# A change to a kernel

A Trainium2 kernel in Tile. Each change is traced through the code before it is run; then its result is given, and at the end why.

## The inputs

From the reference program:

~~~python
D_MODEL = 1024
BATCH = 1
SEQ = 512
DEPTH = 1
CHUNK = 64
D_MIX = D_MODEL
D_RNN = D_MIX // 2
RNN_BLOCKS = 8
RNN_BLOCK = D_RNN // RNN_BLOCKS
CONV_WIDTH = 4
RG_C = 8.0
N_HEADS = 8
HEAD_DIM = 64
D_ATTN = N_HEADS * HEAD_DIM
IDX_HEADS = 8
IDX_DIM = 64
TOPK_KEYS_MAX = 256
Q_BLOCK = 128
N_EXPERTS = 32
TOPK_EXPERTS = 4
D_FF = D_MODEL
SWIGLU_ALPHA = 1.702
SWIGLU_LIMIT = 7.0
MOE_BLOCK = 256
EPS = 1e-6
IN_SPLITS = [D_RNN, D_RNN, D_ATTN, D_ATTN, D_ATTN, IDX_HEADS * IDX_DIM, IDX_DIM, IDX_HEADS]
D_IN = sum(IN_SPLITS)
kernel_name = "hybrid_rglru_dsa_moe_adaln"
_drawn_inputs = setup_inputs
def setup_inputs(seed: int = 0) -> dict:
    key = jax.random.key(seed)
    ks = jax.random.split(key, 26)
    f32 = jnp.float32
    L = DEPTH
    def nrm(k, shape, scale):
        return jax.random.normal(k, shape, f32) * scale
    a_c = jax.random.uniform(ks[12], (L, D_RNN), f32, 0.81, 0.998)
    sig = a_c ** (1.0 / RG_C)
    return {
        "x": nrm(ks[0], (BATCH, SEQ, D_MODEL), 1.0),
        "c": nrm(ks[1], (BATCH, D_MODEL), 1.0),
        "w_ada": nrm(ks[2], (L, D_MODEL, 6 * D_MODEL), 0.5 * D_MODEL ** -0.5),
        "b_ada": nrm(ks[3], (L, 6 * D_MODEL), 0.02),
        "norm1_g": 1.0 + nrm(ks[4], (L, D_MODEL), 0.02),
        "w_in": nrm(ks[5], (L, D_MODEL, D_IN), D_MODEL ** -0.5),
        "conv_w": nrm(ks[6], (L, CONV_WIDTH, D_RNN), CONV_WIDTH ** -0.5),
        "conv_b": nrm(ks[7], (L, D_RNN), 0.02),
        "w_rg_a": nrm(ks[8], (L, RNN_BLOCKS, RNN_BLOCK, RNN_BLOCK), RNN_BLOCK ** -0.5),
        "b_rg_a": nrm(ks[9], (L, D_RNN), 0.02),
        "w_rg_x": nrm(ks[10], (L, RNN_BLOCKS, RNN_BLOCK, RNN_BLOCK), RNN_BLOCK ** -0.5),
        "b_rg_x": nrm(ks[11], (L, D_RNN), 0.02),
        "lru_lambda": jnp.log(sig) - jnp.log1p(-sig),
        "q_norm_g": 1.0 + nrm(ks[13], (L, HEAD_DIM), 0.02),
        "k_norm_g": 1.0 + nrm(ks[14], (L, HEAD_DIM), 0.02),
        "kidx_norm_g": 1.0 + nrm(ks[15], (L, IDX_DIM), 0.02),
        "rg_out_g": 1.0 + nrm(ks[16], (L, D_RNN), 0.02),
        "attn_out_g": 1.0 + nrm(ks[17], (L, D_ATTN), 0.02),
        "w_out": nrm(ks[18], (L, D_MIX, D_MODEL), D_MIX ** -0.5),
        "norm2_g": 1.0 + nrm(ks[19], (L, D_MODEL), 0.02),
        "w_router": nrm(ks[20], (L, D_MODEL, N_EXPERTS), D_MODEL ** -0.5),
        "b_router": nrm(ks[21], (L, N_EXPERTS), 0.01),
        "w1": nrm(ks[22], (L, N_EXPERTS, D_MODEL, 2 * D_FF), D_MODEL ** -0.5),
        "b1": nrm(ks[23], (L, N_EXPERTS, 2 * D_FF), 0.02),
        "w2": nrm(ks[24], (L, N_EXPERTS, D_FF, D_MODEL), D_FF ** -0.5),
        "b2": nrm(ks[25], (L, N_EXPERTS, D_MODEL), 0.02),
    }
def setup_inputs(seed=0):
    import zlib
    import numpy as np
    out = dict(_drawn_inputs(seed))
    spreads = {}
    factors = {'norm1_g': 3.487,
     'conv_b': 3.69,
     'b_rg_a': 8.0,
     'b_rg_x': 8.0,
     'q_norm_g': 8.0,
     'k_norm_g': 8.0,
     'kidx_norm_g': 4.812,
     'rg_out_g': 8.0,
     'attn_out_g': 8.0,
     'norm2_g': 3.954,
     'b_router': 7.618,
     'b1': 8.0,
     'b2': 43.744}
    for name, (base, spread) in spreads.items():
        noise = np.random.default_rng([zlib.crc32(name.encode()), seed]).standard_normal(out[name].shape)
        drawn = base * np.exp(spread * noise) if base else spread * noise
        out[name] = __import__('jax').numpy.asarray(drawn.astype(out[name].dtype))
    for name, factor in factors.items():
        out[name] = (out[name] * factor).astype(out[name].dtype)
    return out
~~~

## The kernel

This version passes the check below.

~~~python
from contextlib import ExitStack
import concourse.bass as bass
import concourse.tile as tile
from concourse import mybir
from concourse._compat import with_exitstack
F32 = mybir.dt.float32
F32R = mybir.dt.float32r
BF = mybir.dt.bfloat16
I32 = mybir.dt.int32
AF = mybir.ActivationFunctionType
OP = mybir.AluOpType
AX = mybir.AxisListType
PSUM = bass.MemoryType.PSUM
DRAM = bass.MemoryType.DRAM
S, D, H, HD, E, FF = 512, 1024, 8, 64, 32, 1024
NT = S // 128
KD = D // 128
EPS = 1e-6
NEG = -1.0e30
GONE = -3.0e38
LIMIT = 7.0
GLU_MAX = 6.9999532
CAP = 128
ARENA = 191
SLOT = 16
MAGIC = float(0x5F1FFFF9)
def at(ap, off, dims):
    return bass.AP(tensor=ap.tensor, offset=ap.offset + off, ap=dims)
@with_exitstack
def layer(ctx, tc, x, c, w_ada, b_ada, norm1_g, w_in, conv_w, conv_b, w_rg_a, b_rg_a, w_rg_x, b_rg_x,
          lru_lambda, q_norm_g, k_norm_g, kidx_norm_g, rg_out_g, attn_out_g, w_out, norm2_g,
          w_router, b_router, w1, b1, w2, b2, out, dbg=None):
    nc = tc.nc
    V, A, T, G = nc.vector, nc.scalar, nc.tensor, nc.gpsimd
    dbg = dbg or {}
    def dump(name, t):
        if name in dbg:
            nc.gpsimd.dma_start(dbg[name], t)
    const = ctx.enter_context(tc.tile_pool(name="const", bufs=1))
    dram = ctx.enter_context(tc.tile_pool(name="dram", bufs=1, space=DRAM))
    psp = ctx.enter_context(tc.tile_pool(name="psp", bufs=1, space=PSUM))
    base = (nc.sbuf_usable_end - ARENA * 1024) // 1024 * 1024
    views = {}
    h2_d = dram.tile([S, D], F32, name="h2_d")
    mod_d = dram.tile([4, D], F32, name="mod_d")
    out_rows = out[0]
    bk = [psp.tile([128, 512], F32, name=f"bank{i}") for i in range(8)]
    turn = {}
    def bank(*which):
        n = turn[which] = turn.get(which, -1) + 1
        return bk[which[n % len(which)]]
    def mem(kb, *shape, dt=F32):
        n = 1
        for d in shape:
            n *= d
        key = (kb, n, dt)
        if key not in views:
            assert kb * 1024 % 32 == 0 and kb * 1024 + n * (2 if dt == BF else 4) <= ARENA * 1024
            views[key] = nc.alloc_sbuf_tensor_at(f"mem{len(views)}", [128, n], dt, offset=base + int(kb * 1024)).ap()
        v = views[key]
        if len(shape) > 1:
            names = "abcd"[:len(shape)]
            v = v.rearrange(f"p ({' '.join(names)}) -> p {' '.join(names)}", **dict(zip(names, shape)))
        return v
    def pair(kb, blocks, n, per, src):
        step = per * n / 256
        raw = [mem(kb + step * j, per, n) for j in range(blocks // per)]
        for j, t in enumerate(raw):
            src(t, slice(j * per, j * per + per))
        return raw, [mem(kb + step * j, per, n, dt=F32R) for j in range(blocks // per)]
    R = [SLOT * i for i in range(7)]
    hh, hl = mem(R[5], KD, S, dt=F32R), mem(R[6], KD, S, dt=F32R)
    qiT = mem(R[3], H, S, dt=F32R)
    zq, zk = mem(R[3], NT, 512), mem(R[3] + 8, NT, 512)
    yR, yT = mem(R[4], 4, S), mem(R[4] + 8, 4, S)
    zv = mem(112, NT, 512)
    kiwi = mem(120, NT, HD + H)
    whi_at = (121.125, 131.375)
    wrt, cs32 = mem(139.375, KD, E), mem(140.375, KD, 32)
    xn = mem(141.625, NT, D)
    xr_gx = mem(141.625, 8, S + 3)
    xrp, gx = xr_gx[:, 0:4, :], xr_gx[:, 4:8, 0:S]
    kih, kil = mem(157.75, S, dt=F32R), mem(159.75, S, dt=F32R)
    kds = mem(161.75, S)
    rls = [mem(165.75 + 2 * j, S) for j in range(2)]
    masks = mem(169.75, 1280)
    mask = [masks[:, 64 * i * (i + 1):64 * (i + 1) * (i + 2)] for i in range(NT)]
    kh = mem(141.625, H, S, dt=F32R)
    kl = mem(161.75, 4, S, dt=F32R)
    qT = mem(174.75, H, S, dt=F32R)
    Ps = [mem(121.125 + 2 * j, S) for j in range(4)]
    PTs = [mem(129.125 + 2 * j, 4, 128) for j in range(4)]
    part = mem(R[6], NT, D)
    g1r, A2r, sh2r, h2 = [mem(R[0] + 4 * j, D) for j in range(4)]
    sqB = mem(137.125, 4, 128)
    x2T = mem(157.75, KD, 128)
    jp = mem(187, 128, dt=I32)
    G.iota(jp, pattern=[[1, 128]], base=0, channel_multiplier=-1)
    ident = const.tile([128, 128], F32)
    V.tensor_scalar(ident, jp, 0.0, None, op0=OP.is_equal)
    later = const.tile([128, 128], BF)
    V.tensor_scalar(later, jp, 0.0, None, op0=OP.is_gt)
    onesb = const.tile([128, 128], BF)
    V.memset(onesb, 1.0)
    ones = const.tile([128, 1], F32)
    V.memset(ones, 1.0)
    slots = const.tile([128, 128], BF)
    G.iota(slots, pattern=[[1, 128]], base=0, channel_multiplier=0, allow_small_or_imprecise_dtypes=True)
    pcol = const.tile([128, 1], F32)
    G.iota(pcol, pattern=[[0, 1]], base=0, channel_multiplier=1, allow_small_or_imprecise_dtypes=True)
    fold = const.tile([128, E], F32)
    V.tensor_add(fold, ident[:, 0:32], ident[:, 32:64])
    V.tensor_add(fold, fold, ident[:, 64:96])
    V.tensor_add(fold, fold, ident[:, 96:128])
    g2r = const.tile([128, D], F32)
    def rstd_of(ss, n, name, t=None):
        if t is None:
            t = const.tile([128, 3, ss.shape[-1]], F32, name=name)
        v, y, q = t[:, 0], t[:, 1], t[:, 2]
        V.tensor_scalar(v, ss, 1.0 / n, EPS, op0=OP.mult, op1=OP.add)
        yi = y.bitcast(I32)
        V.tensor_scalar(yi, v.bitcast(I32), 1, None, op0=OP.logical_shift_right)
        V.tensor_scalar(yi, yi, -1.0, MAGIC, op0=OP.mult, op1=OP.add)
        for a, b in ((0.703952253, 0.703952253 * 2.38924456), (0.5, 1.5), (0.5, 1.5)):
            V.scalar_tensor_tensor(q, y, -a, v, op0=OP.mult, op1=OP.mult)
            V.tensor_mul(q, q, y)
            V.scalar_tensor_tensor(y, q, b, y, op0=OP.add, op1=OP.mult)
        return y
    def hilo(hi, lo, src, sub=None):
        A.copy(hi, src)
        (sub or V).tensor_sub(lo, src, hi)
    def mm3(p, ah, al, bh, bl, k, n):
        T.matmul(p, ah, bh, start=(k == 0), stop=False)
        T.matmul(p, al, bh, start=False, stop=False)
        T.matmul(p, ah, bl, start=False, stop=(k == n - 1))
    nc.sync.dma_start(xn, x[0].rearrange("(i p) d -> p i d", p=128))
    cc = const.tile([128, KD], F32)
    nc.scalar.dma_start(cc, at(c, 0, [[KD, 128], [1, KD]]))
    bcols = const.tile([128, 3, KD], F32)
    nc.scalar.dma_start(bcols[:, 0, :], at(b_ada, D, [[KD, 128], [1, KD]]))
    nc.scalar.dma_start(bcols[:, 1, :], at(b_ada, 0, [[KD, 128], [1, KD]]))
    nc.scalar.dma_start(bcols[:, 2, :], at(norm1_g, 0, [[KD, 128], [1, KD]]))
    wa_v = w_ada[0].rearrange("(p k) n -> p k n", k=KD)
    wi_v = w_in[0].rearrange("(p k) n -> p k n", k=KD)
    ada = [mem(R[3 + j], 4, D) for j in range(4)]
    def load_ada(v, k, n):
        t = ada[2 * (1 - v) + k // 4]
        nc.sync.dma_start(t[:, k % 4:k % 4 + n], wa_v[:, k:k + n, v * D:(v + 1) * D])
    load_ada(1, 0, 4)
    load_ada(1, 4, 4)
    load_ada(0, 0, 4)
    sv = mem(188, 128)[0:43]
    r0 = 0
    for src, n in ((conv_w, 16), (conv_b, 4), (b_rg_a, 4), (b_rg_x, 4), (lru_lambda, 4), (rg_out_g, 4), (attn_out_g, 4)):
        nc.scalar.dma_start(sv[r0:r0 + n, :], at(src, 0, [[128, n], [1, 128]]))
        r0 += n
    for src in (q_norm_g, k_norm_g, kidx_norm_g):
        nc.scalar.dma_start(sv[r0:r0 + 1, :], at(src, 0, [[0, 1], [0, 2], [1, 64]]))
        r0 += 1
    def load_vki(t, ks):
        nc.sync.dma_start(t[:, :, 0:256], wi_v[:, ks, 2304:2560])
        nc.sync.dma_start(t[:, :, 256:328], wi_v[:, ks, 3072:3144])
    def load_in(kb, c0, n=512):
        return pair(kb, KD, n, 2, lambda t, ks: nc.sync.dma_start(t, wi_v[:, ks, c0:c0 + n]))
    def part_of(t, a, b):
        return [v[:, :, a:b] for v in t[0]], [v[:, :, a:b] for v in t[1]]
    ss = const.tile([128, NT], F32)
    for i in range(NT):
        A.activation(mem(R[0] + 4 * i, D), xn[:, i, :], AF.Square, accum_out=ss[:, i:i + 1])
    w_vki = pair(R[2], KD, 328, 2, load_vki)
    for k in range(4, 8):
        load_ada(0, k, 1)
    w_qi = load_in(R[0], 2560)
    w_xr = load_in(R[1], 0)
    cs = const.tile([128, KD], F32)
    A.activation(cs, cc, AF.Tanh, scale=0.5)
    V.scalar_tensor_tensor(cs, cs, 1.0, cc, op0=OP.add, op1=OP.mult)
    V.tensor_scalar(cs32, cs[:, :, None].to_broadcast([128, KD, 32]), 0.5, None, op0=OP.mult)
    svt = const.tile([128, 43], F32)
    p0 = bank(7)
    T.transpose(p0[:, :43], sv, ident[:43, :43])
    V.tensor_copy(svt, p0[:, :43])
    V.tensor_scalar(svt[:, 20:28], svt[:, 20:28], 0.5, None, op0=OP.mult)
    cw = lambda j, b: svt[:, j * 4 + b:j * 4 + b + 1]
    cb = lambda b: svt[:, 16 + b:17 + b]
    bra = lambda b: svt[:, 20 + b:21 + b]
    brx = lambda b: svt[:, 24 + b:25 + b]
    grg = lambda b: svt[:, 32 + b:33 + b]
    gat = lambda b: svt[:, 36 + b:37 + b]
    gq, gk, gki = svt[:, 40:41], svt[:, 41:42], svt[:, 42:43]
    coef = const.tile([128, 4], F32)
    A.activation(coef, svt[:, 28:32], AF.Exp, scale=-1.0)
    A.activation(coef, coef, AF.Ln, bias=1.0)
    V.tensor_scalar(coef, coef, -4.0, None, op0=OP.mult)
    rs1 = rstd_of(ss, D, "rs1")
    for i in range(NT):
        V.tensor_scalar(xn[:, i, :], xn[:, i, :], rs1[:, i:i + 1], None, op0=OP.mult)
    pa = bank(6)
    for k in range(KD):
        for g in range(4):
            t = ada[2 * (g // 2) + k // 4][:, k % 4, :].rearrange("q (p j) -> q j p", j=KD)
            T.matmul(pa[32 * g:32 * g + 32, :], cs32[:, k, :], t[:, 4 * (g % 2):4 * (g % 2) + 4, :],
                     start=(k == 0), stop=(k == KD - 1))
    ada1 = mem(184.75, 512)
    V.tensor_copy(ada1, pa)
    pt = bank(7).rearrange("p (j m) -> p j m", j=4)
    for j in range(4):
        T.transpose(pt[:, j, :], ada1[:, j * 128:(j + 1) * 128], ident)
    A1 = const.tile([128, KD], F32)
    B1 = const.tile([128, KD], F32)
    for o, b, m in ((A1, 0, 0), (B1, 1, 64)):
        V.tensor_add(o.rearrange("p (g j) -> p g j", g=2), pt[:, :, m:m + 64:32].rearrange("p j g -> p g j"),
                     bcols[:, b, :].rearrange("p (g j) -> p g j", g=2))
    V.scalar_tensor_tensor(A1, A1, 1.0, bcols[:, 2, :], op0=OP.add, op1=OP.mult)
    for k in range(KD):
        p = bank(2, 3)
        for i in range(NT):
            T.transpose(p[:, i * 128:(i + 1) * 128], xn[:, i, k::KD], ident)
        h = mem(176.75 + 2 * (k % 4), S)
        V.tensor_scalar(h, p, A1[:, k:k + 1], B1[:, k:k + 1], op0=OP.mult, op1=OP.add)
        A.activation(hh[:, k, :], p, AF.Identity, scale=A1[:, k:k + 1], bias=B1[:, k:k + 1])
        (G if k % 2 else V).tensor_sub(hl[:, k, :], h, hh[:, k, :])
    npiece = [0]
    def split_in(raw, low, sub=None):
        npiece[0] += 1
        hi = mem(whi_at[(npiece[0] + 1) % 2], KD, raw[0].shape[2], dt=F32R)
        for q in range(4):
            hilo(hi[:, 2 * q:2 * q + 2], low[q], raw[q], sub)
        return hi, lambda k: low[k // 2][:, k % 2]
    def tok_piece(t, evac, sub=None):
        n = t[0][0].shape[2]
        hi, lo = split_in(*t, sub)
        for i in range(NT):
            p = bank(0, 1)
            sl = slice(i * 128, (i + 1) * 128)
            for k in range(KD):
                mm3(p[:, :n], hh[:, k, sl], hl[:, k, sl], hi[:, k, :], lo(k), k, KD)
            evac(i, p)
    def ch_piece(t, evac, b0, sub=None):
        hi, lo = split_in(*t, sub)
        for b in range(2):
            p = bank(0, 1)
            sl = slice(b * 128, (b + 1) * 128)
            for k in range(KD):
                mm3(p, hi[:, k, sl], lo(k)[:, sl], hh[:, k, :], hl[:, k, :], k, KD)
            evac(b0 + b, p)
    def halves(piece, t, evac, sub=None):
        for a in range(2):
            piece(part_of(t, 256 * a, 256 * a + 256), *evac(a), sub)
    def ev_vki(i, p):
        A.copy(zv[:, i, 256:512], p[:, 0:256])
        A.copy(kiwi[:, i, :], p[:, 256:328])
    def ev_tok(z, c0):
        return lambda i, p: A.copy(z[:, i, c0:c0 + 256], p[:, :256])
    def ev_qi(b, p):
        a, o = 2 * b, 2 * b + 1
        A.copy(qiT[0:64, a, :], p[0:64])
        V.tensor_sub(qiT[64:128, a, :], p[0:64], qiT[0:64, a, :])
        A.copy(qiT[64:128, o, :], p[64:128])
        V.tensor_sub(qiT[0:64, o, :], p[64:128], qiT[64:128, o, :])
    def ev_xr(b, p):
        A.copy(xrp[:, b, 3:], p)
    def ev_xg(b, p):
        A.activation(gx[:, b, :], p, AF.Gelu_apprx_tanh)
    hi, lo = split_in(*w_vki)
    ps = [bk[j] for j in (0, 1, 4, 5)]
    for k in range(KD):
        for i in range(NT):
            sl = slice(i * 128, (i + 1) * 128)
            mm3(ps[i][:, :328], hh[:, k, sl], hl[:, k, sl], hi[:, k, :], lo(k), k, KD)
    for i in range(NT):
        ev_vki(i, ps[i])
    halves(ch_piece, w_qi, lambda a: (ev_qi, 2 * a))
    ssk = const.tile([128, NT], F32)
    for i in range(NT):
        A.activation(rls[0][:, 0:HD], kiwi[:, i, 0:HD], AF.Square, accum_out=ssk[:, i:i + 1])
    rki = rstd_of(ssk, HD, "rki")
    p = bank(4, 5)
    for i in range(NT):
        kd = kds.rearrange("p (i a d) -> p i a d", i=NT, a=2)[:, i]
        V.tensor_scalar(kd, kiwi[:, i, None, 0:HD].to_broadcast([128, 2, HD]), rki[:, i:i + 1], None, op0=OP.mult)
        T.transpose(p[:, i * 128:(i + 1) * 128], kd.rearrange("p a b -> p (a b)"), ident)
    A.activation(kih, p, AF.Copy, scale=gki)
    V.scalar_tensor_tensor(kil, p, gki, kih, op0=OP.mult, op1=OP.subtract)
    wis = const.tile([128, NT, H], F32)
    V.tensor_scalar(wis, kiwi[:, :, HD:], float(8 ** -0.5), None, op0=OP.mult)
    rl_n = [0]
    def scores(i):
        n = 128 * (i + 1)
        sc = mask[i]
        for h in range(H):
            p = bank(2, 3)
            q = qiT[:, h, i * 128:(i + 1) * 128]
            T.matmul(p[:, :n], q, kih[:, :n], start=True, stop=False)
            T.matmul(p[:, :n], q, kil[:, :n], start=False, stop=True)
            rl_n[0] += 1
            rl = rls[rl_n[0] % 2]
            A.activation(rl[:, :n], p[:, :n], AF.Relu, scale=float(HD ** -0.5))
            if h == 0:
                V.tensor_scalar(sc[:, :n], rl[:, :n], wis[:, i, 0:1], None, op0=OP.mult)
            else:
                V.scalar_tensor_tensor(sc[:, :n], rl[:, :n], wis[:, i, h:h + 1], sc[:, :n], op0=OP.mult, op1=OP.add)
        V.memset(sc[0:64, n - 64:n], NEG)
    m8s = [[const.tile([128, 8], F32, name=f"m8{i}{j}") for j in range(2)] for i in range(NT)]
    def select(i, r):
        sc, m8 = mask[i], m8s[i][r % 2]
        V.max(m8, sc)
        V.match_replace(sc, m8, sc, GONE)
        if r == 15:
            V.tensor_scalar(sc, sc, 0.5 * GONE, NEG, op0=OP.is_gt, op1=OP.mult)
    V.memset(mask[0], 0.0)
    V.memset(mask[0][0:64, 64:128], NEG)
    bd = mem(R[4] + 8, 2, 4, 128)
    def load_bd():
        G.memset(bd, 0.0)
        for g, w in enumerate((w_rg_a, w_rg_x)):
            for s in range(2):
                nc.scalar.dma_start(bd[s * 64:(s + 1) * 64, g, :, s * 64:(s + 1) * 64],
                                    w[0, s::2].rearrange("b i j -> i b j"))
    def rg_in(b):
        o = 174.75 + 8 * (b % 2)
        u, m, a2, ti = [mem(o + 2 * j, S) for j in range(4)]
        a = xrp[:, b, 3:]
        A.activation(u, xrp[:, b, 0:S], AF.Identity, scale=cw(0, b), bias=cb(b))
        for j in range(1, 4):
            V.scalar_tensor_tensor(u, xrp[:, b, j:j + S], cw(j, b), u, op0=OP.mult, op1=OP.add)
        for g, bias, t in ((0, bra(b), m), (1, brx(b), ti)):
            p = bank(4, 5)
            T.matmul(p, bd[:, g, b, :], u, start=True, stop=True)
            A.activation(t, p, AF.Tanh, scale=0.5, bias=bias)
        A.activation(a, m, AF.Exp, scale=coef[:, b:b + 1], bias=coef[:, b:b + 1])
        A.activation(m, m, AF.Tanh, scale=coef[:, b:b + 1], bias=coef[:, b:b + 1])
        A.activation(a2, a, AF.Square)
        V.scalar_tensor_tensor(m, a2, 1.0, m, op0=OP.add, op1=OP.mult)
        V.scalar_tensor_tensor(u, ti, 1.0, u, op0=OP.add, op1=OP.mult)
    def rg_out(b):
        o = 174.75 + 8 * (b % 2)
        u, m = mem(o, S), mem(o + 2, S)
        G.tensor_mul(u, u, m)
        V.tensor_tensor_scan(yR[:, b, :], xrp[:, b, 3:], u, 0.0, OP.mult, OP.add)
    def rg(b0):
        for b in (b0, b0 + 1):
            rg_in(b)
        for b in (b0, b0 + 1):
            m = mem(174.75 + 8 * (b % 2) + 2, S)
            A.activation(m, m, AF.Sqrt, scale=-0.25)
        for b in (b0, b0 + 1):
            rg_out(b)
    for i in range(1, NT):
        scores(i)
    nld = [0]
    def modulate(st):
        va, vb = ((2, 4), (3, 5))[st]
        brow, rowf, n2row = [mem(R[4] + 2 * j, 512) for j in range(3)]
        for u, v in enumerate((va, vb)):
            nc.sync.dma_start(brow[64 * u:64 * u + 64, :], at(b_ada, v * D, [[512, 2], [0, 32], [1, 512]]))
        if st == 0:
            nc.sync.dma_start(n2row[64:128, :], at(norm2_g, 0, [[512, 2], [0, 32], [1, 512]]))
        p = bank(7)
        for k in range(KD):
            for g in range(4):
                v = (va, vb)[g // 2]
                nld[0] += 1
                t = mem((161.75, 163.75, 129.125)[nld[0] % 3], 512)
                nc.sync.dma_start(t, wa_v[:, k, v * D + 512 * (g % 2):v * D + 512 * (g % 2) + 512])
                T.matmul(p[32 * g:32 * g + 32, :], cs32[:, k, :], t, start=(k == 0), stop=(k == KD - 1))
        V.tensor_add(rowf, p, brow)
        if st == 0:
            V.scalar_tensor_tensor(rowf[64:128, :], rowf[64:128, :], 1.0, n2row[64:128, :], op0=OP.add, op1=OP.mult)
        nc.sync.dma_start(mod_d[2 * st:2 * st + 2, :].rearrange("v (h n) -> (v h) n", h=2), rowf[0:128:32, :])
    modulate(0)
    for r in range(16):
        select(1, r)
    G.memset(xrp[:, :, 0:3], 0.0)
    load_bd()
    w_xg = load_in(R[2], 512)
    halves(ch_piece, w_xr, lambda a: (ev_xr, 2 * a), G)
    w_k = load_in(R[0], 1536)
    modulate(1)
    rg(0)
    halves(ch_piece, w_xg, lambda a: (ev_xg, 2 * a), G)
    rg(2)
    brt = const.tile([128, E], F32)
    nc.scalar.dma_start(brt, at(b_router, 0, [[0, 128], [1, E]]))
    nc.scalar.dma_start(wrt, w_router[0].rearrange("(p k) e -> p k e", k=KD))
    b1h = const.tile([128, FF], F32R)
    b1f = mem(174.75, FF)
    for q in range(2):
        for s in range(2):
            nc.scalar.dma_start(b1f[64 * q + 32 * s:64 * q + 32 * s + 32], b1[0, :, q * FF:(q + 1) * FF])
    b1o = b1f.rearrange("p (f two) -> p f two", two=2)[:, :, 1]
    V.tensor_scalar(b1o, b1o, 1.0, None, op0=OP.add)
    A.copy(b1h, b1f)
    for q in range(2):
        s = slice(64 * q + 32, 64 * q + 64)
        V.tensor_sub(b1h[s], b1f[s], b1h[s])
    w_q = load_in(R[1], 1024)
    dump("gx", gx)
    dump("xr", xrp)
    for b in range(4):
        G.tensor_mul(yR[:, b, :], gx[:, b, :], yR[:, b, :])
    dump("yR", yR)
    def norm_heads(z, name, kb, tmp):
        sa = const.tile([128, NT * H], F32, name="sa" + name)
        for i in range(NT):
            sq = tmp[i % 2].rearrange("p (h d) -> p h d", h=H)
            A.activation(sq, z[:, i].rearrange("p (h d) -> p h d", h=H), AF.Square)
            V.reduce_sum(sa[:, i * H:(i + 1) * H], sq, axis=AX.X)
        return rstd_of(sa, HD, name, mem(kb, 3, NT * H)).rearrange("p (i h) -> p i h", i=NT)
    def prep_k(pr, r):
        k2 = mem(R[4] + 8 + 4 * (pr % 2), NT, 2, 2, HD)
        for i in range(NT):
            z = zk[:, i, pr * 128:(pr + 1) * 128].rearrange("p (h d) -> p h d", h=2)
            (G if i % 2 else V).tensor_mul(k2[:, i], z[:, :, None, :].to_broadcast([128, 2, 2, HD]),
                         r[:, i, 2 * pr:2 * pr + 2, None, None].to_broadcast([128, 2, 2, HD]))
        for s in range(2):
            a = slice(64 * s, 64 * s + 64)
            p = bank(4, 5)
            for i in range(NT):
                T.transpose(p[:, i * 128:(i + 1) * 128], k2[:, i, s].rearrange("p a d -> p (a d)"), ident)
            A.activation(kh[:, 2 * pr + s, :], p, AF.Copy, scale=gk)
            V.scalar_tensor_tensor(kl[a, pr, :], p[a], gk[a], kh[a, 2 * pr + s, :], op0=OP.mult, op1=OP.subtract)
    def prep_q(pr):
        p = bank(4, 5)
        for i in range(NT):
            T.transpose(p[:, i * 128:(i + 1) * 128], zq[:, i, pr * 128:(pr + 1) * 128], ident)
        for s in range(2):
            a, b = slice(64 * s, 64 * s + 64), slice(64 - 64 * s, 128 - 64 * s)
            h = 2 * pr + s
            A.activation(qT[a, h, :], p[a], AF.Copy, scale=gq[a])
            V.scalar_tensor_tensor(qT[b, h, :], p[a], gq[a], qT[a, h, :], op0=OP.mult, op1=OP.subtract)
    halves(tok_piece, w_k, lambda a: (ev_tok(zk, 256 * a),), G)
    rk = norm_heads(zk, "k", 157.75, rls)
    for pr in range(4):
        prep_k(pr, rk)
    w_v = load_in(R[2], 2048, 256)
    halves(tok_piece, w_q, lambda a: (ev_tok(zq, 256 * a),), G)
    rq = norm_heads(zq, "q", 159.25, [mem(174.75 + 2 * j, S) for j in range(2)])
    for i in range(NT):
        z = zq[:, i].rearrange("p (h d) -> p h d", h=H)
        (G if i % 2 else V).tensor_mul(z, z, rq[:, i, :, None].to_broadcast([128, H, HD]))
    for pr in range(4):
        prep_q(pr)
    tok_piece(w_v, ev_tok(zv, 0), G)
    wo_v = w_out[0].rearrange("(b p) n -> p b n", p=128)
    wo = [pair(R[a], 4, D, 1, lambda t, bs, a=a: nc.sync.dma_start(t, wo_v[:, 4 * a + bs.start:4 * a + bs.stop]))
          for a in range(2)]
    natt = [0]
    def attend(i):
        n = 128 * (i + 1)
        ts = slice(i * 128, (i + 1) * 128)
        po = bank(6)
        for h in range(H):
            pr, s = h // 2, h % 2
            a = slice(64 * s, 64 * s + 64)
            p = bank(2, 3)
            T.matmul(p[:, :n], qT[:, h, ts], kh[:, h, :n], start=True, stop=False)
            T.matmul(p[:, :n], qT[a, h, ts], kl[a, pr, :n], start=False, stop=True)
            natt[0] += 1
            P, PT = Ps[natt[0] % 4], PTs[natt[0] % 4]
            st = const.tile([128, 3], F32, name="st", tag="st", bufs=4)
            V.tensor_tensor_reduce(P[:, :n], p[:, :n], mask[i], -float(HD ** -0.5), 3.0e38,
                                   OP.add, OP.min, st[:, 0:1])
            A.activation(P[:, :n], P[:, :n], AF.Exp, scale=-1.0, bias=st[:, 0:1], accum_out=st[:, 1:2])
            V.reciprocal(st[:, 2:3], st[:, 1:2])
            (V if h % 2 else G).tensor_scalar(P[:, :n], P[:, :n], st[:, 2:3], None, op0=OP.mult)
            pp = bank(4, 5)
            for j in range(i + 1):
                T.transpose(pp[:, j * 128:(j + 1) * 128], P[:, j * 128:(j + 1) * 128], ident)
            A.copy(PT[:, 0:i + 1, :], pp[:, :n].rearrange("p (j q) -> p j q", j=i + 1))
            for j in range(i + 1):
                T.matmul(po[a, pr * 128:(pr + 1) * 128], zv[:, j, h * HD:(h + 1) * HD], PT[:, j, :],
                         start=(j == 0), stop=(j == i))
        A.copy(yT[:, :, ts], po.rearrange("p (r q) -> p r q", r=4))
    def split_out(a, kb, g):
        raw, low = wo[a]
        hi = mem(kb, 4, D, dt=F32R)
        for b in range(4):
            A.activation(hi[:, b], raw[b][:, 0], AF.Copy, scale=g(b))
            V.scalar_tensor_tensor(low[b][:, 0], raw[b][:, 0], g(b), hi[:, b], op0=OP.mult, op1=OP.subtract)
        return hi, [v[:, 0] for v in low]
    def token_sums(p, sq, i):
        for b in range(4):
            T.matmul(p, sq[:, b, i * 128:(i + 1) * 128], ones, start=(b == 0), stop=(b == 3))
    ssA = const.tile([128, NT], F32)
    mh, ml = mem(R[3], 4, S, dt=F32R), mem(R[3] + 8, 4, S, dt=F32R)
    def rg_half():
        p = bank(7)
        sq = mem(R[6], 4, S)
        for b in range(4):
            A.activation(sq[:, b], yR[:, b], AF.Square)
        for i in range(NT):
            token_sums(p[:, i:i + 1], sq, i)
        V.tensor_copy(ssA, p[:, 0:NT])
        r = rstd_of(ssA, 512, "rA")
        for b in range(4):
            hilo(mh[:, b], ml[:, b], yR[:, b])
        wh, wl = split_out(0, R[2], grg)
        return r, wh, wl
    def rg_out_tile(i, r, wh, wl):
        for n in range(2):
            p = bank(0, 1)
            ns = slice(n * 512, (n + 1) * 512)
            for b in range(4):
                sl = slice(i * 128, (i + 1) * 128)
                mm3(p, mh[:, b, sl], ml[:, b, sl], wh[:, b, ns], wl[b][:, ns], b, 4)
            A.activation(part[:, i, ns], p, AF.Copy, scale=r[:, i:i + 1])
    def rows_of(st):
        for t, v in (((g1r, 0), (A2r, 1)), ((sh2r, 2), (g2r, 3)))[st]:
            nc.sync.dma_start(t, at(mod_d, v * D, [[0, 128], [1, D]]))
    def with_x(i):
        xt = mem(R[3] + 4 * (i % 2), D)
        nc.sync.dma_start(xt, x[0, i * 128:(i + 1) * 128, :])
        G.tensor_mul(part[:, i], part[:, i], g1r)
        G.tensor_add(part[:, i], part[:, i], xt)
    selb = const.tile([128, NT, E], BF)
    gts = const.tile([128, NT, E], F32)
    c0 = const.tile([128, E], F32)
    def router_weights():
        cols = const.tile([128, 2, KD], F32, name="cols2")
        for j in range(2):
            nc.sync.dma_start(cols[:, j, :], at(mod_d, (1 + j) * D, [[KD, 128], [1, KD]]))
        p = bank(7)
        for k in range(KD):
            T.matmul(p[:, :E], cols[:, 1, k:k + 1].to_broadcast([128, 128]), wrt[:, k, :], start=(k == 0), stop=(k == KD - 1))
        V.tensor_add(c0, p[:, :E], brt)
        V.tensor_mul(wrt, wrt, cols[:, 0, :, None].to_broadcast([128, KD, E]))
    def attn_out_tile(i, wh, wl):
        y = yT[:, :, i * 128:(i + 1) * 128]
        A.activation(sqB, y, AF.Square)
        p = bank(7)
        token_sums(p[:, 0:1], sqB, 0)
        r = rstd_of(p[:, 0:1], 512, f"rB{i}")
        bh, bl = [mem(R[4] + 4 * (i % 2) + 2 * j, 4, 128, dt=F32R) for j in range(2)]
        hilo(bh, bl, y)
        o = part[:, i]
        for n in range(2):
            p = bank(0, 1)
            ns = slice(n * 512, (n + 1) * 512)
            for b in range(4):
                mm3(p, bh[:, b], bl[:, b], wh[:, b, ns], wl[b][:, ns], b, 4)
            V.scalar_tensor_tensor(p, p, r, g1r[:, ns], op0=OP.mult, op1=OP.mult)
            V.tensor_add(o[:, ns], o[:, ns], p)
        for q in range(2):
            p = bank(4, 5)
            for k in range(4):
                T.transpose(p[:, k * 128:(k + 1) * 128], o[:, 4 * q + k::KD], ident)
            A.copy(x2T[:, 4 * q:4 * q + 4, :], p.rearrange("p (k t) -> p k t", k=4))
        ss2 = const.tile([128, 1], F32, name=f"ss2_{i}")
        A.activation(h2, o, AF.Square, accum_out=ss2)
        p = bank(7)
        for k in range(KD):
            T.matmul(p[:, :E], x2T[:, k, :], wrt[:, k, :], start=(k == 0), stop=(k == KD - 1))
        r = rstd_of(ss2, D, f"r2{i}")
        lg = const.tile([128, E], F32, name="lgr", tag="lgr", bufs=2)
        V.scalar_tensor_tensor(lg, p[:, :E], r, c0, op0=OP.mult, op1=OP.add)
        if "logits" in dbg:
            nc.gpsimd.dma_start(dbg["logits"][i * 128:(i + 1) * 128, :], lg)
        m8 = const.tile([128, 8], F32, name="m8r", tag="m8r", bufs=2)
        V.max(m8, lg)
        st = const.tile([128, 8], F32, name="str", tag="str", bufs=2)
        V.tensor_scalar(st[:, 0:1], m8[:, 0:1], -1.0, None, op0=OP.mult)
        A.activation(st[:, 4:8], m8[:, 0:4], AF.Exp, bias=st[:, 0:1], accum_out=st[:, 1:2])
        V.memset(m8[:, 4:8], 3.0e38)
        mr = const.tile([128, E], F32, name="mr", tag="mr", bufs=2)
        V.match_replace(mr, m8, lg, GONE)
        V.tensor_scalar(selb[:, i, :], mr, 0.5 * GONE, None, op0=OP.is_lt)
        V.reciprocal(st[:, 2:3], st[:, 1:2])
        A.activation(lg, lg, AF.Exp, bias=st[:, 0:1])
        V.scalar_tensor_tensor(gts[:, i, :], lg, st[:, 2:3], selb[:, i, :], op0=OP.mult, op1=OP.mult)
        V.scalar_tensor_tensor(h2, o, r, A2r, op0=OP.mult, op1=OP.mult)
        G.tensor_add(h2, h2, sh2r)
        nc.sync.dma_start(h2_d[i * 128:(i + 1) * 128, :], h2)
    for r in range(16):
        for i in (2, 3):
            select(i, r)
    attend(0)
    half_a = rg_half()
    attend(1)
    router_weights()
    for i in range(NT):
        rg_out_tile(i, *half_a)
    rows_of(0)
    rows_of(1)
    half_b = split_out(1, R[5], gat)
    for i in range(NT):
        with_x(i)
    attend(2)
    attn_out_tile(0, *half_b)
    attn_out_tile(1, *half_b)
    attend(3)
    attn_out_tile(2, *half_b)
    attn_out_tile(3, *half_b)
    dump("yT", yT)
    pos = const.tile([128, NT, E], F32)
    pay = const.tile([128, NT, E, 5], BF)
    for i in range(NT):
        G.memset(pay[:, i, :, 0], float(i))
        G.tensor_copy(pay[:, i, :, 1], pcol.to_broadcast([128, E]))
    pp = bank(2, 3)
    for i in range(NT):
        for j in range(i):
            T.matmul(pp[:, i * E:(i + 1) * E], onesb, selb[:, j, :], start=(j == 0), stop=False)
        T.matmul(pp[:, i * E:(i + 1) * E], later, selb[:, i, :], start=(i == 0), stop=True)
    for j in range(NT):
        T.matmul(pp[:, NT * E:NT * E + E], onesb, selb[:, j, :], start=(j == 0), stop=(j == NT - 1))
    cnt = const.tile([128, E], F32)
    V.tensor_copy(cnt, pp[:, NT * E:NT * E + E])
    un = mem(142, NT, E)
    ps_ = mem(142.5, NT, E)
    V.tensor_copy(ps_, pp[:, :NT * E].rearrange("p (i e) -> p i e", i=NT))
    for i in range(NT):
        V.tensor_scalar(un[:, i, :], cnt, pcol, float(128 * i), op0=OP.add, op1=OP.add)
    V.tensor_sub(un, un, ps_)
    V.tensor_sub(ps_, ps_, un)
    V.tensor_mul(ps_, ps_, selb)
    V.tensor_add(pos, ps_, un)
    rem = mem(143, NT, E)
    V.tensor_copy(pay[:, :, :, 2], gts)
    V.tensor_sub(rem, gts, pay[:, :, :, 2])
    V.tensor_copy(pay[:, :, :, 3], rem)
    V.tensor_sub(rem, rem, pay[:, :, :, 3])
    V.tensor_copy(pay[:, :, :, 4], rem)
    dump("gts", gts)
    dump("pos", pos)
    idx_all = const.tile([128, E], I32)
    gate_all = const.tile([128, E], F32)
    xg = mem(112, D)
    ah, al = mem(116, KD, CAP, dt=F32R), mem(120, KD, CAP, dt=F32R)
    xhl = [(mem(124 + 8 * j, KD, CAP, dt=F32R), mem(128 + 8 * j, KD, CAP, dt=F32R)) for j in range(2)]
    act, lin = mem(140, FF), mem(144, FF)
    hib = [mem(148 + 8 * j, 2 * FF, dt=F32R) for j in range(4)]
    ys = [mem(183 + 4 * j, D) for j in range(2)]
    nhi = [0]
    nslot = [0]
    def hi_buf():
        nhi[0] += 1
        return hib[nhi[0] % 4]
    order = (2, 3, 1, 5, 4, 0, 6)
    def wslot(blocks, n, per, src):
        nslot[0] += 1
        return pair(R[order[(nslot[0] - 1) % 7]], blocks, n, per, lambda t, ks: nc.sync.dma_start(t, src(ks)))
    def route(e0, n, place=None, load=None):
        place = place or (lambda i, e: pos[:, i, e:e + 1])
        load = load or (lambda i, e: pay[:, i, e, :])
        p = bank(4, 5)
        for e in range(e0, e0 + n):
            oh = mem(181 + e % 2, NT, CAP, dt=BF)
            for i in range(NT):
                V.tensor_scalar(oh[:, i, :], slots, place(i, e), None, op0=OP.is_equal)
            for i in range(NT):
                T.matmul(p[:, (e - e0) * 8:(e - e0) * 8 + 5], oh[:, i, :], load(i, e),
                         start=(i == 0), stop=(i == NT - 1))
        v = const.tile([128, 8, 5], F32, name="rtv", tag="rtv", bufs=2)
        V.tensor_copy(v[:, :n], p[:, :8 * n].rearrange("p (n c) -> p n c", c=8)[:, :, 0:5])
        V.scalar_tensor_tensor(idx_all[:, e0:e0 + n], v[:, :n, 0], 128.0, v[:, :n, 1], op0=OP.mult, op1=OP.add)
        V.tensor_add(v[:, :n, 2], v[:, :n, 2], v[:, :n, 3])
        V.tensor_add(gate_all[:, e0:e0 + n], v[:, :n, 2], v[:, :n, 4])
    def gather(e):
        G.indirect_dma_start(out=xg, out_offset=None, in_=h2_d,
                             in_offset=bass.IndirectOffsetOnAxis(ap=idx_all[:, e:e + 1], axis=0))
    def turn_x(e):
        xh, xl = xhl[e % 2]
        for q in range(2):
            p = bank(4, 5).rearrange("p (k t) -> p k t", k=4)
            for k in range(4):
                T.transpose(p[:, k, :], xg[:, 4 * q + k::KD], ident)
            hilo(xh[:, 4 * q:4 * q + 4], xl[:, 4 * q:4 * q + 4], p)
    w1_v = w1[0].rearrange("e (p k) n -> e p k n", k=KD)
    w2_v = w2[0].rearrange("e (p k) n -> e p k n", k=KD)
    def pick(e, q, sel):
        V.tensor_add(sel, ident[:, 64 * q + e:64 * q + e + 1].to_broadcast([128, CAP]),
                     ident[:, 64 * q + 32 + e:64 * q + 33 + e].to_broadcast([128, CAP]))
    def up(e, pick=pick, src=lambda e: w1_v[e]):
        xh, xl = xhl[e % 2]
        pu = bk[0:4]
        for q in range(2):
            sel = mem(180 + 0.5 * q, CAP, dt=F32R)
            pick(e, q, sel)
            for n in range(2):
                T.matmul(pu[2 * q + n], sel, b1h[:, n * 512:(n + 1) * 512], start=True, stop=False)
        for q in range(4):
            raw, low = wslot(2, 2 * FF, 1, lambda ks: src(e)[:, 2 * q + ks.start:2 * q + ks.stop, :])
            for j in range(2):
                k = 2 * q + j
                hi, lo = hi_buf(), low[j][:, 0]
                A.copy(hi, raw[j][:, 0])
                if k in (2, 6):
                    G.tensor_sub(lo, raw[j][:, 0], hi)
                else:
                    V.tensor_sub(lo, raw[j][:, 0], hi)
                for n in range(4):
                    T.matmul(pu[n], xh[:, k, :], hi[:, n * 512:(n + 1) * 512], start=False, stop=False)
                for n in range(4):
                    T.matmul(pu[n], xl[:, k, :], hi[:, n * 512:(n + 1) * 512], start=False, stop=False)
                for n in range(4):
                    T.matmul(pu[n], xh[:, k, :], lo[:, n * 512:(n + 1) * 512], start=False, stop=(k == KD - 1))
        for n in range(4):
            u = pu[n].rearrange("p (f two) -> p f two", two=2)
            sl = slice(n * 256, (n + 1) * 256)
            A.activation(act[:, sl], u[:, :, 0], AF.Gelu_apprx_sigmoid)
            V.tensor_scalar(lin[:, sl], u[:, :, 1], LIMIT + 1.0, 1.0 - LIMIT, op0=OP.min, op1=OP.max)
        V.scalar_tensor_tensor(act, act, GLU_MAX, lin, op0=OP.min, op1=OP.mult)
    def turn_act(e):
        for q in range(2):
            p = bank(4, 5).rearrange("p (k t) -> p k t", k=4)
            for k in range(4):
                T.transpose(p[:, k, :], act[:, 4 * q + k::KD], ident)
            hilo(ah[:, 4 * q:4 * q + 4], al[:, 4 * q:4 * q + 4], p)
    def down(e, src=lambda e: w2_v[e]):
        py = bk[6:8]
        for q in range(2):
            raw, low = wslot(4, D, 2, lambda ks: src(e)[:, 4 * q + ks.start:4 * q + ks.stop, :])
            for j in range(2):
                r, lo = [v[j].rearrange("p m n -> p (m n)") for v in (raw, low)]
                hi = hi_buf()
                A.copy(hi, r)
                V.tensor_sub(lo, r, hi)
                for m in range(2):
                    k = 4 * q + 2 * j + m
                    sl = [slice(m * D + n * 512, m * D + (n + 1) * 512) for n in range(2)]
                    for n in range(2):
                        T.matmul(py[n], ah[:, k, :], hi[:, sl[n]], start=(k == 0), stop=False)
                    for n in range(2):
                        T.matmul(py[n], al[:, k, :], hi[:, sl[n]], start=False, stop=False)
                    for n in range(2):
                        T.matmul(py[n], ah[:, k, :], lo[:, sl[n]], start=False, stop=(k == KD - 1))
        y = ys[e % 2]
        for n in range(2):
            sl = slice(n * 512, (n + 1) * 512)
            A.activation(y[:, sl], py[n], AF.Copy, scale=gate_all[:, e:e + 1])
        G.tensor_mul(y, y, g2r)
        G.indirect_dma_start(out=out_rows, out_offset=bass.IndirectOffsetOnAxis(ap=idx_all[:, e:e + 1], axis=0),
                             in_=y, in_offset=None, compute_op=OP.add)
    route(0, 4)
    gather(0)
    turn_x(0)
    gather(1)
    b2t = mem(187, D)
    nc.scalar.dma_start(b2t[0:E], b2[0])
    for i in range(NT):
        p = bank(4, 5)
        T.transpose(p[:E, :128], gts[:, i, :], ident)
        gT = mem(144 + 0.5 * (i % 2), 128)[0:E]
        V.tensor_copy(gT, p[:E, :128])
        for n in range(2):
            q = bank(6, 7)
            T.matmul(q, gT, b2t[0:E, n * 512:(n + 1) * 512], start=True, stop=True)
            o = part[:, i, n * 512:(n + 1) * 512]
            tmp = mem(183 + 2 * n, 512)
            V.tensor_mul(tmp, q, g2r[:, n * 512:(n + 1) * 512])
            V.tensor_add(o, o, tmp)
        G.dma_start(out_rows[i * 128:(i + 1) * 128, :], part[:, i, :])
    for e in range(E):
        if e % 4 == 2 and e + 2 < E:
            route(e + 2, 4)
        up(e)
        if e + 1 < E:
            turn_x(e + 1)
        if e + 2 < E:
            gather(e + 2)
        if e:
            down(e - 1)
        turn_act(e)
    down(E - 1)
    nb = const.tile([128, E], F32)
    upto = const.tile([128, E], F32)
    wk = mem(112, E)
    ones_e = mem(112.25, E)
    V.memset(ones_e, 1.0)
    V.tensor_scalar(nb, cnt, float(CAP), None, op0=OP.is_gt)
    for j in range(2, S // CAP):
        V.tensor_scalar(wk, cnt, float(j * CAP), None, op0=OP.is_gt)
        V.tensor_add(nb, nb, wk)
    V.tensor_tensor_scan(upto, ones_e, nb, 0.0, OP.mult, OP.add)
    more = const.tile([128, 1], I32)
    V.tensor_copy(more, upto[:, E - 1:E])
    now = const.tile([128, 1], F32)
    V.memset(now, 0.0)
    half = const.tile([128, 2], F32)
    V.memset(half, 0.0)
    V.memset(half[0:64, 0:1], 1.0)
    V.memset(half[64:128, 1:2], 1.0)
    blocks = nc.values_load(more[0:1, 0:1], min_val=0, max_val=S * 4 // (CAP + 1))
    with tc.For_i(0, blocks, 1):
        col = const.tile([128, 4], F32)
        ei = const.tile([128, 1], I32)
        hot = mem(112.5, E)
        V.tensor_scalar(wk, upto, now, None, op0=OP.is_le)
        V.reduce_sum(col[:, 0:1], wk, axis=AX.X)
        V.tensor_mul(wk, wk, nb)
        V.reduce_sum(col[:, 1:2], wk, axis=AX.X)
        V.tensor_sub(col[:, 2:3], col[:, 1:2], now)
        V.tensor_scalar(col[:, 2:3], col[:, 2:3], -1.0, float(CAP), op0=OP.add, op1=OP.mult)
        V.tensor_scalar(now, now, 1.0, None, op0=OP.add)
        V.tensor_copy(ei, col[:, 0:1])
        V.tensor_scalar(hot, slots[:, 0:E], col[:, 0:1], None, op0=OP.is_equal)
        V.tensor_mul(wk, hot, fold)
        V.reduce_sum(col[:, 3:4], wk, axis=AX.X)
        posE = mem(113, NT)
        payE = mem(113.5, NT, 5, dt=BF)
        for i in range(NT):
            V.tensor_mul(wk, hot, pos[:, i, :])
            V.reduce_sum(posE[:, i:i + 1], wk, axis=AX.X)
            for m in range(5):
                V.tensor_mul(wk, hot, pay[:, i, :, m])
                V.reduce_sum(col[:, 1:2], wk, axis=AX.X)
                V.tensor_copy(payE[:, i, m:m + 1], col[:, 1:2])
        V.tensor_scalar(posE, posE, col[:, 2:3], None, op0=OP.add)
        ev = nc.values_load(ei[0:1, 0:1], engines=[mybir.EngineType.SP], min_val=0, max_val=E - 1)
        def pick_e(e, q, sel):
            V.tensor_scalar(col[:, 1:2], half[:, q:q + 1], col[:, 3:4], None, op0=OP.mult)
            V.tensor_copy(sel, col[:, 1:2].to_broadcast([128, CAP]))
        route(0, 1, lambda i, e: posE[:, i:i + 1], lambda i, e: payE[:, i, :])
        gather(0)
        turn_x(0)
        up(0, pick_e, lambda e: w1[0, bass.ds(ev, 1)].rearrange("e (p k) n -> p (e k) n", k=KD))
        turn_act(0)
        down(0, lambda e: w2[0, bass.ds(ev, 1)].rearrange("e (p k) n -> p (e k) n", k=KD))
_INS = ['x', 'c', 'w_ada', 'b_ada', 'norm1_g', 'w_in', 'conv_w', 'conv_b', 'w_rg_a', 'b_rg_a', 'w_rg_x', 'b_rg_x',
        'lru_lambda', 'q_norm_g', 'k_norm_g', 'kidx_norm_g', 'rg_out_g', 'attn_out_g', 'w_out', 'norm2_g',
        'w_router', 'b_router', 'w1', 'b1', 'w2', 'b2']
def kernel(**inputs):
    import numpy as np
    import concourse.bacc as bacc
    from concourse.bass_utils import run_bass_kernel_spmd
    nc = bacc.Bacc("TRN2", target_bir_lowering=False, num_devices=1)
    arrays, args = {}, []
    for name in _INS:
        a = np.ascontiguousarray(inputs[name])
        arrays[f"in_{name}_dram"] = a
        args.append(nc.dram_tensor(f"in_{name}_dram", a.shape, mybir.dt.from_np(a.dtype), kind="ExternalInput").ap())
    args.append(nc.dram_tensor("out_0_dram", (1, S, D), F32, kind="ExternalOutput").ap())
    with tile.TileContext(nc) as tc:
        layer(tc, *args)
    r = run_bass_kernel_spmd(nc, [arrays], core_ids=[0])
    return r.results[0]["out_0_dram"]
~~~

## The check

Each version is built for the chip and then run in the instruction-level simulator with its race detector on. The run must end, and the outputs must be finite and agree with the reference within bounds. A version can fail by a data race, a semaphore race, a deadlock, NaN or inf, wrong values, a read of memory that it has not written, or a refusal by the build. The simulator fills memory that was never written with NaN and refuses most reads of bytes that still belong to an earlier tile. Tile gives a tile its slot at its first write; tiles of one tag take their slots in the order in which the code first writes them, while other ready work may be reordered; a deadlock over slots is found when the kernel is built.

## Change 1, to the kernel above

~~~diff
--- before.py
+++ after.py
@@ -261,7 +261,7 @@
     def ev_xr(b, p):
         A.copy(xrp[:, b, 3:], p)
     def ev_xg(b, p):
-        A.activation(gx[:, b, :], p, AF.Gelu_apprx_tanh)
+        A.copy(gx[:, b, :], p)
     hi, lo = split_in(*w_vki)
     ps = [bk[j] for j in (0, 1, 4, 5)]
     for k in range(KD):
@@ -317,37 +317,29 @@
             for s in range(2):
                 nc.scalar.dma_start(bd[s * 64:(s + 1) * 64, g, :, s * 64:(s + 1) * 64],
                                     w[0, s::2].rearrange("b i j -> i b j"))
+    rg_u, rg_m = mem(174.75, 4, S), mem(182.75, 4, S)
     def rg_in(b):
-        o = 174.75 + 8 * (b % 2)
-        u, m, a2, ti = [mem(o + 2 * j, S) for j in range(4)]
-        a = xrp[:, b, 3:]
+        u, m, a = rg_u[:, b], rg_m[:, b], xrp[:, b, 3:]
         A.activation(u, xrp[:, b, 0:S], AF.Identity, scale=cw(0, b), bias=cb(b))
         for j in range(1, 4):
             V.scalar_tensor_tensor(u, xrp[:, b, j:j + S], cw(j, b), u, op0=OP.mult, op1=OP.add)
-        for g, bias, t in ((0, bra(b), m), (1, brx(b), ti)):
-            p = bank(4, 5)
-            T.matmul(p, bd[:, g, b, :], u, start=True, stop=True)
-            A.activation(t, p, AF.Tanh, scale=0.5, bias=bias)
+        pr, pi = bank(4, 5), bank(4, 5)
+        T.matmul(pr, bd[:, 0, b, :], u, start=True, stop=True)
+        T.matmul(pi, bd[:, 1, b, :], u, start=True, stop=True)
+        A.activation(m, pr, AF.Tanh, scale=0.5, bias=bra(b))
+        A.activation(pi, pi, AF.Tanh, scale=0.5, bias=brx(b))
+        V.scalar_tensor_tensor(u, pi, 1.0, u, op0=OP.add, op1=OP.mult)
         A.activation(a, m, AF.Exp, scale=coef[:, b:b + 1], bias=coef[:, b:b + 1])
         A.activation(m, m, AF.Tanh, scale=coef[:, b:b + 1], bias=coef[:, b:b + 1])
-        A.activation(a2, a, AF.Square)
-        V.scalar_tensor_tensor(m, a2, 1.0, m, op0=OP.add, op1=OP.mult)
-        V.scalar_tensor_tensor(u, ti, 1.0, u, op0=OP.add, op1=OP.mult)
-    def rg_out(b):
-        o = 174.75 + 8 * (b % 2)
-        u, m = mem(o, S), mem(o + 2, S)
-        G.tensor_mul(u, u, m)
-        V.tensor_tensor_scan(yR[:, b, :], xrp[:, b, 3:], u, 0.0, OP.mult, OP.add)
-    def rg(b0):
-        for b in (b0, b0 + 1):
-            rg_in(b)
-        for b in (b0, b0 + 1):
-            m = mem(174.75 + 8 * (b % 2) + 2, S)
-            A.activation(m, m, AF.Sqrt, scale=-0.25)
-        for b in (b0, b0 + 1):
-            rg_out(b)
-    for i in range(1, NT):
-        scores(i)
+        A.activation(pr, a, AF.Square)
+        V.scalar_tensor_tensor(m, pr, 1.0, m, op0=OP.add, op1=OP.mult)
+    def rg_out():
+        A.activation(rg_m, rg_m, AF.Sqrt, scale=-0.25)
+        A.activation(gx, gx, AF.Gelu_apprx_tanh)
+        for b in range(4):
+            G.tensor_mul(rg_u[:, b], rg_u[:, b], rg_m[:, b])
+            V.tensor_tensor_scan(yR[:, b], xrp[:, b, 3:], rg_u[:, b], 0.0, OP.mult, OP.add)
+            G.tensor_mul(yR[:, b], gx[:, b], yR[:, b])
     nld = [0]
     def modulate(st):
         va, vb = ((2, 4), (3, 5))[st]
@@ -368,6 +360,8 @@
         if st == 0:
             V.scalar_tensor_tensor(rowf[64:128, :], rowf[64:128, :], 1.0, n2row[64:128, :], op0=OP.add, op1=OP.mult)
         nc.sync.dma_start(mod_d[2 * st:2 * st + 2, :].rearrange("v (h n) -> (v h) n", h=2), rowf[0:128:32, :])
+    for i in range(1, NT):
+        scores(i)
     modulate(0)
     for r in range(16):
         select(1, r)
@@ -377,9 +371,10 @@
     halves(ch_piece, w_xr, lambda a: (ev_xr, 2 * a), G)
     w_k = load_in(R[0], 1536)
     modulate(1)
-    rg(0)
+    for b in range(4):
+        rg_in(b)
     halves(ch_piece, w_xg, lambda a: (ev_xg, 2 * a), G)
-    rg(2)
+    rg_out()
     brt = const.tile([128, E], F32)
     nc.scalar.dma_start(brt, at(b_router, 0, [[0, 128], [1, E]]))
     nc.scalar.dma_start(wrt, w_router[0].rearrange("(p k) e -> p k e", k=KD))
@@ -397,8 +392,6 @@
     w_q = load_in(R[1], 1024)
     dump("gx", gx)
     dump("xr", xrp)
-    for b in range(4):
-        G.tensor_mul(yR[:, b, :], gx[:, b, :], yR[:, b, :])
     dump("yR", yR)
     def norm_heads(z, name, kb, tmp):
         sa = const.tile([128, NT * H], F32, name="sa" + name)
~~~

### Trace

**Step 1. The hunks in order.**
- `ev_xg`: the evacuation of the w_xg product from banks 0/1 into `gx` becomes a plain ScalarE copy; the Gelu is gone from here.
- `rg_u, rg_m = mem(174.75, 4, S), mem(182.75, 4, S)`: two four-block views replace the rotating sets u/m/a2/ti of `174.75 + 8 * (b % 2)`.
- `rg_in(b)`: two banks of (4,5) are taken at once. The second tanh writes over its own bank, and the square goes to bank `pr` instead of SBUF.
- `rg_out()`: one Sqrt over `rg_m`, one Gelu over `gx`, then per block a multiply, a scan and the gate multiply.
- `scores(1..3)` moves below the definition of `modulate`, still ahead of `modulate(0)`.
- Calls: four `rg_in` before the w_xg pieces, one `rg_out` after; the old `yR` multiply loop is deleted.
- No pool tag and no explicit semaphore is touched.

**Step 2. Bytes of the new views.** Each is 4·512·4 = 8192 B. `rg_u` covers 174.75 to 182.75 KiB, `rg_m` 182.75 to 190.75.
- The assertion needs 182.75·1024 = 187136 to be a multiple of 32: 5848·32 = 187136, so it holds. The end is 195328 B against ARENA·1024 = 195584, which leaves 256 B.
- The old code reached `174.75 + 8 + 8` = 190.75 too, so the span has not grown.

**Step 3. Is anything else alive in 174.75 to 190.75 while the four blocks wait?**
- `masks` runs from 169.75 for 1280·4 = 5 KiB and ends exactly at 174.75.
- The `h` tiles (176.75 to 184.75), `ada1` (184.75 to 186.75), `jp` (187) and `sv` (188 to 188.5) were all last read before `rg_in(0)`.
- Between `rg_in(3)` and `rg_out()` stand only the w_xg halves. They use `whi_at` at 121.125 and 131.375, 8 KiB each with 256 columns, so they end at 129.125 and 139.375. Their raw pieces are in R[2], 32 to 48 KiB. Neither meets rg_u or rg_m.
- `w_k` loads into R[0], below 16 KiB. `modulate(1)` streams into 161.75, 163.75 and 129.125, with rows at 64 to 70.
- `b1f` at 174.75 is written after `rg_out()` in the code. Tile records that as write after read on overlapping addresses, the same kind of dependence by which R[0..6] change owner.

So u and m of all four blocks survive until `rg_out`.

**Step 4. `rg_in` by hand, b = 0.**
- u = Identity(xrp[0, 0:512]) with scale and bias, then j = 1..3 add the shifted reads. The last shift reads columns 3 to 514, which reaches the end of the row of 515. Halo columns 0:3 come from `G.memset(xrp[:, :, 0:3], 0.0)`, the rest from `ev_xr`.
- pr and pi: `bank` advances its counter per call, so the two are different members of (4,5). Each takes one matmul with start and stop of 512 fp32, exactly one bank.
- `A.activation(m, pr, Tanh)` gives m = tanh of the a gate. pr is then free.
- `A.activation(pi, pi, Tanh)` reads and writes one bank on ScalarE in fp32, which the Trainium skill's PSUM page allows: 4-byte writes. It is elementwise at equal addresses, so the read and write of one element coincide.
- `V.scalar_tensor_tensor(u, pi, 1.0, u)` has one PSUM tensor input and one SBUF input; that page warns only of two PSUM inputs. Both matmuls must have read u before this write. Does anything order it? It reads pi, which follows the second matmul, and the tracked write after read on u covers both.
- `a = Exp(coef*m + coef)` goes into `xrp[:, b, 3:]`, then m is overwritten by Tanh. The Exp stands first on the same engine and Tile tracks that hazard.
- `A.activation(pr, a, Square)` writes the whole 512-column bank, then V forms m = (pr+1)·m.

**Step 5. Are the values those of the old code?** Old: m = (a²+1)·tanh(coef(t+1)) and u = (ti+1)·u. New: the same two, in another order. Could moving the u update up have fed a changed u to something? None of the lines it moved across reads u, so no. Without `a2` and `ti` no later line reads those names.

**Step 6. b = 1, 2, 3.** The counter goes on by two, so each block reuses pr in one bank and pi in the other. For b = 1 the matmul into pr must wait for V's read of the squared data, and the one into pi for V's read of the tanh. Both are whole accesses of pool tiles `bk[4]`, `bk[5]`, so Tile orders them. A `start=True` matmul overwrites, so the ScalarE data left there cannot be accumulated. Bank conflicts between ScalarE and VectorE are serialized per bank within the tensor.

`Exp` of block b writes only row b of xrp, while block b+1 reads row b+1 from column 0. Row b ends at 515 and row b+1 starts there, so the halo zeros of b+1 are not touched.

**Step 7. Blocks 2 and 3 now run before the w_xg halves; are their inputs ready?** The w_xr halves call `ev_xr` with b0 = 0 and then 2, so rows 0..3 all exist. `bd` at 72 to 76 KiB was filled by `load_bd()`, zeros first and the eight diagonal blocks after. `yR` at 64 to 72 shares bytes with modulate's `brow`/`rowf`/`n2row`, but the first scan comes after `modulate(1)` in code.

**Step 8. `rg_out()`.**
- Sqrt over [128, 4, 512] in place with scale −0.25. Its argument is −0.25·(1+a²)·tanh(negative), at least zero in each element as before. All four m are written.
- Gelu in place over `gx`, four runs of 512 with pitch 515. `ev_xg` wrote b = 0,1 and then 2,3 with 512 columns each, so no unwritten byte is read; columns 512 to 514 are excluded by `0:S`. An fp32 copy before the Gelu loses nothing.
- b = 0: G multiplies rg_u by rg_m, all SBUF. V scans with a = xrp[0, 3:] into yR[0]. G then multiplies yR[0] by gx[0]. Is the multiply applied twice? The old loop after `w_q` is deleted, so it is applied once. b = 3 is the same.
- The scan input is the a block, left intact since `rg_in`: nothing rewrites xrp between.

**Step 9. Moved `scores`.** It closes over `qiT`, `kih`, `kil`, `rls` and `mask`, none touched by the definition of `modulate`. `nld` is a Python list only. `modulate(0)` overwrites 161.75 to 165.75 after `kds` was transposed, as before. `select(1, r)` still follows `scores(1)`.

**Step 10. Later readers.** `rg_half` squares yR and splits it; yR holds the gated scan. `kh` at 141.625 (16 KiB) overwrites xrp and gx after the last reads in `rg_out`, again in code order. `norm_heads` and `qT` reuse 174.75 afterwards. No new tagged tile exists, so no slot cycle can appear.

**Step 11. Weighing.** No fault is met. The riskiest new access is the in-place use of banks 4/5, `A.activation(pi, pi, ...)` with `A.activation(pr, a, AF.Square)`. It closes by `pr, pi = bank(4, 5), bank(4, 5)` giving distinct banks, and by the one-PSUM-input form of both VectorE reads. The forecast is that the version ends with the right values.

Verdict before the run: it passes the check (chance of passing: 95 in 100).

### Result

The version passed the check.

## Why change 1 passed

A near version read memory that it had not written, or went out of bounds:

~~~text
RuntimeError: Attempt to read data for sbuf tensor mem18_91 (id: 24) accessed memory that's uninitialized
~~~

From that version to this one:

~~~diff
--- before.py
+++ after.py
@@ -361,4 +361,6 @@
             V.scalar_tensor_tensor(rowf[64:128, :], rowf[64:128, :], 1.0, n2row[64:128, :], op0=OP.add, op1=OP.mult)
         nc.sync.dma_start(mod_d[2 * st:2 * st + 2, :].rearrange("v (h n) -> (v h) n", h=2), rowf[0:128:32, :])
+    for i in range(1, NT):
+        scores(i)
     modulate(0)
     for r in range(16):
~~~

The easiest place to break was the move of the score loop. The change deletes `for i in range(1, NT): scores(i)` after the old `rg` and puts it back before `modulate(0)`. Only `scores(i)` gives `mask[1]`, `mask[2]` and `mask[3]` their first contents. `V.memset(mask[0], 0.0)` and `V.memset(mask[0][0:64, 64:128], NEG)` fill `mask[0]` alone.

The near version has the deletion without the two restored lines. Its first reader in code order is `V.max(m8, sc)` in `select(1, r)`. Counting the new keys in `mem` from `hh` as view 0 gives `kds` 15, the two `rls` 16 and 17, and `masks` 18. So `mem18` in the message is the mask buffer. The message does not name the reading instruction; `V.max` in `select(1, r)` is likely.

The rest holds because `rg_u` and `rg_m` keep all four blocks apart in 174.75 to 190.75 KiB until `rg_out()`. `pr, pi = bank(4, 5), bank(4, 5)` also yields two different banks. The simulator rule on unwritten memory, stated by the check and the message, decides the near case.

The trace in hindsight. Step 9 decided it, with "`select(1, r)` still follows `scores(1)`". It checks `mask[1]` only in passing; the same loop also feeds `mask[2]` and `mask[3]`. Step 11 ranks the in-place use of banks 4/5 as the riskiest access, while the near run broke on the moved writer.

Step 7 is false in "the eight diagonal blocks after": `load_bd()` fills 2 gates × 4 groups × 2 halves = 16 diagonal blocks, through four DMAs. The conclusion there stands.

The pass settles, for the simulator, the in-place tanh and Gelu and the reuse of 174.75 to 190.75 KiB. Chip behaviour is not run.

To carry over. When a change rewrites a region and moves a loop out of it, find the moved calls in the new text and check that every buffer they alone initialise is written before its first reader, here `mask[1]` to `mask[3]` before `select`.
